# A change to a kernel

A Trainium2 kernel in raw Bass. Each change is traced through the code before it is run; then its result is given, and at the end why.

## The inputs

From the reference program:

~~~python
D_MODEL = 1024
BATCH = 1
SEQ = 128
DEPTH = 2
DEC_BATCH = 1
DEC_SEQ = 512
PAST_LEN = 128
GRID_W = 64
HEAD_DIM = 64
N_Q_HEADS = 8
N_KV_HEADS = 2
Q_PER_KV = N_Q_HEADS // N_KV_HEADS
ATTN_W = N_Q_HEADS * HEAD_DIM
KV_W = N_KV_HEADS * HEAD_DIM
WINDOW = 128
BLOCK = 128
ATTN_SCALE = 0.125
ROPE_THETA = 10000.0
NEG = -1e30
RWKV_HEADS = 4
RWKV_W = RWKV_HEADS * HEAD_DIM
DECAY_RANK = 64
ICLR_RANK = 64
GATE_RANK = 128
SHIFT_WIDTH = 3
DECAY_SCALE = 0.6065306597126334
GN_EPS = 64e-5
RWKV_IN_W = 3 * RWKV_W + GATE_RANK + 2 * DECAY_RANK + 2 * ICLR_RANK
RWKV_SPLITS = (RWKV_W, 2 * RWKV_W, 3 * RWKV_W, 3 * RWKV_W + GATE_RANK,
               3 * RWKV_W + GATE_RANK + 2 * DECAY_RANK)
FNET_GROUPS = 4
FNET_W = FNET_GROUPS * HEAD_DIM
MIX_W = ATTN_W + RWKV_W + FNET_W
IN_W = ATTN_W + 2 * KV_W + RWKV_IN_W + FNET_W
IN_SPLITS = (ATTN_W, ATTN_W + KV_W, ATTN_W + 2 * KV_W, ATTN_W + 2 * KV_W + RWKV_IN_W)
D_FF = -(-8 * D_MODEL // (3 * 256)) * 256
RMS_EPS = 1e-6
~~~

The reference program's inputs, by name, type and shape:

~~~text
x_prompt: float32 [1, 128, 1024]
x_sample: float32 [1, 512, 1024]
cache_k: float32 [1, 2, 128, 2, 64]
cache_v: float32 [1, 2, 128, 2, 64]
state_rwkv: float32 [1, 2, 2, 4, 64, 64]
c: float32 [1, 1024]
c_ctx: float32 [1024]
w_ada: float32 [2, 1024, 6144]
b_ada: float32 [2, 6144]
norm_mix_g: float32 [2, 1024]
norm_ffn_g: float32 [2, 1024]
w_in: float32 [2, 1024, 2176]
w_out: float32 [2, 1024, 1024]
attn_sink: float32 [2, 8]
rwkv_shift_w: float32 [2, 3, 1152]
rwkv_w0: float32 [2, 2, 256]
rwkv_w_up: float32 [2, 2, 64, 256]
rwkv_a0: float32 [2, 2, 256]
rwkv_a_up: float32 [2, 2, 64, 256]
rwkv_g_up: float32 [2, 128, 256]
rwkv_k_k: float32 [2, 256]
rwkv_k_a: float32 [2, 256]
rwkv_r_k: float32 [2, 4, 64]
rwkv_ln_g: float32 [2, 256]
rwkv_ln_b: float32 [2, 256]
ffn_w_in: float32 [2, 1024, 5632]
ffn_w_out: float32 [2, 2816, 1024]
norm_final_g: float32 [1024]
~~~

## The kernel

This version passes the check below. Parts that the changes do not touch are left out, as marked.

~~~python
import math
import numpy as np
import concourse.bass as bass
from concourse import mybir
from contextlib import ExitStack
D = 1024
NC_ = 128
NL = 512
T = NL + NC_
DEPTH = 2
KT = D // 128
DFF = 2816
# ... lines 13 to 15 left out
CH = 64
NCH = T // CH
LCH = NL // CH
DECAY = 0.6065306597126334
# ... lines 20 to 33 left out
PR_ADA, PR_NMIX, PR_NFFN, PR_SHIFT, PR_W0, PR_A0, PR_KK, PR_KA, PR_RK, PR_LNG, PR_LNB = (
    0, 48, 56, 64, 91, 95, 99, 101, 103, 105, 107)
NPR = 109
# ... lines 37 to 58 left out
SIDE = ((0, "rw", 0), (0, "ada", 4))
# ... lines 60 to 65 left out
    for i, (_, kind, _) in enumerate(CHUNKS):
# ... lines 67 to 82 left out
UNITS = split_units()
# ... lines 84 to 139 left out
NPAIR = sum(len(g) for g in GROUPS)
def chain_steps(group):
    per_chain = {}
    for p, ht, d, t in group:
# ... lines 144 to 160 left out
        for p, ht, d, t in group:
            if g in (0, CTX_GROUP, 3):
                cur[(ht, d)] = (0, None)
        for (p, ht, d, t, hf, ck) in chain_steps(group):
# ... lines 165 to 179 left out
    def __init__(self, sem, per_layer, primed=0):
        self.sem, self.per, self.made, self.primed = sem, per_layer, 0, primed
# ... lines 182 to 184 left out
    def upto(self, l, n):
        assert l * self.per + n + self.primed > 0
        return l * self.per + n + self.primed
# ... lines 188 to 193 left out
        self.eng, self.sem, self.n = eng, sem, 0
    def after(self, ins):
        self.n += 1
        ins.then_inc(self.sem, 1)
        self.eng.wait_ge(self.sem, self.n)
def build(nc, I, O):
# ... lines 200 to 204 left out
    MUL, ADD, SUB, MAX = ALU.mult, ALU.add, ALU.subtract, ALU.max
    ctx = ExitStack()
    with ctx:
        def sb(name, shape):
            return ctx.enter_context(nc.sbuf_tensor(name, shape, f32))
        signals = {}
        def sig(name, per, primed=0):
            s = Signal(ctx.enter_context(nc.semaphore(name)), per, primed)
            signals[name] = s
            return s
        def sem(name):
            return ctx.enter_context(nc.semaphore(name))
        x = sb("x", [128, KT, T])
        ring = sb("ring", [128, SLOTS, SLOT_W])
        def over(name, shape, dt):
            with nc.sbuf_tensor(name, shape, dt) as t_:
# ... lines 221 to 230 left out
        eye64 = sb("eye64", [128, 64])
# ... lines 232 to 236 left out
        par = sb("par", [128, NPR])
# ... lines 238 to 246 left out
        omka = sb("omka", [128, 2])
# ... lines 248 to 252 left out
        back = sb("back", [128, 2, NCH])
# ... lines 254 to 264 left out
        with nc.sbuf_tensor("h", [128, KT, T], f32) as h, nc.sbuf_tensor("mix", [128, 25736], f32) as mix:
            pass
        def sbr(name, shape):
            return ctx.enter_context(nc.sbuf_tensor(name, shape, f32r))
        with ExitStack() as part:
            def sbp(name, shape):
                return part.enter_context(nc.sbuf_tensor(name, shape, f32r))
# ... lines 272 to 292 left out
        ident, swapm, onesD, ones64, mean64 = (mats[:, i, :] for i in range(5))
        def mixv(at, n):
            return mix[:, at:at + n]
        def rows(at, n):
            return mix[:, at:at + n * T].rearrange("p (a t) -> p a t", t=T)
        ush = rows(0, 9)
        qt = rows(5760, 4)
        kt = mixv(8320, T)
        vtok = mixv(8960, T)
        uf = rows(9600, 2)
        S2 = rows(S2_AT, 2)
        CC = rows(12160, 2)
        E0 = 13440
        raw = mix[:, E0:E0 + 1286].rearrange("p (a t) -> p a t", t=643)
        e01 = rows(E0, 2)
        KK = mixv(14726, T)
        rot = mixv(15366, T)
        PB = 16006
        PW = 2272
# ... lines 312 to 342 stand in the diff
        cx_table = mixv(24714, 256)
        chan_table, cos_table = mixv(22664, 512), mixv(23176, 2 * (NH + 1))
        sin_table = mixv(23690, 2 * (NH - 1))
        sums_at = (dft_rows[:, 0:2 * T].rearrange("p (a t) -> p a t", a=2), CC)
        rate_at = (uf, S2)
        mid_at = (mixv(24970, 2 * NCH).rearrange("p (d c) -> p d c", d=2), mid[:, :, :])
        end_at = (mixv(24970 + 2 * NCH, 2 * NCH).rearrange("p (d c) -> p d c", d=2), end[:, :, :])
        turned_in = mix[:, 24200:24200 + 2 * NH].rearrange("p (a t) -> p a t", a=2)
        RAW_W = 516
        Pm = mix[:, PB:PB + 6 * RAW_W].rearrange("p (m g t) -> p m g t", m=3, g=2)
# ... lines 353 to 358 stand in the diff
        a1 = ush[:, 7:9, :]
        row_of_out = (qt[:, 0, :], qt[:, 1, :], qt[:, 2, :], qt[:, 3, :],
                      ush[:, 2, :], ush[:, 3, :], uf[:, 0, :], uf[:, 1, :])
        rate = (KK, KK1)
        rate_sq = (e01[:, 0, :], rot)
# ... lines 364 to 370 stand in the diff
        grow = mix[:, 3840 + 5 * D:3840 + 6 * D]
        PS = ctx.enter_context(nc.psum_tensor("PS", [128, 8, 512], f32))
        ps = [PS[:, i, :] for i in range(8)]
# ... lines 374 to 425 left out
        scaled_ready = sig("scaled_ready", 2)
# ... lines 427 to 435 left out
        n2 = NPAIR
        s0_ps = sig("s0_ps", 4, primed=1)
        s0_sb = sig("s0_sb", 4)
        tok_ps, tok_sb = sig("tok_ps", n2), sig("tok_sb", n2)
        prod_ps, lp_sb, diag_sb, near_sb = (sig(x_, n2) for x_ in ("prod_ps", "lp_sb", "diag_sb", "near_sb"))
# ... lines 441 to 447 stand in the diff
        y_ps, y_sb = sig("y_ps", n2), sig("y_sb", n2)
# ... lines 449 to 486 left out
        def unit_weights(l, u):
            _, ck, g, nk = UNITS[u]
# ... lines 489 to 644 left out
        def _(e):
# ... lines 646 to 654 left out
            for l in range(DEPTH):
# ... lines 656 to 674 left out
                def bonus_raw(t):
                    nc.gpsimd.tensor_tensor(bon[t], ush[:, t, :], ush[:, 2 + t, :], MUL).then_inc(rk_raw(), 1)
# ... lines 677 to 682 left out
                for u in range(2, UNIT_OF[("q", 2)]):
                    weight_low(u)
                    if u in between:
                        kind, t = between[u]
                        kind(t)
                e.wait_ge(ld_rope.sem, ld_rope.upto(l, 16))
                for r in range(5):
                    weight_low(UNIT_OF[("q", 2)] + r)
                    dst = qt[:, r, 0:NL] if r < 4 else kt[:, 0:NL]
                    e.wait_ge(rot_raw.sem, rot_raw.upto(l, r + 1))
                    nc.gpsimd.tensor_tensor(dst, raw[:, r % 2, 0:NL], rope[:, 0, :], MUL).then_inc(rot_cos(), 1)
# ... lines 694 to 703 left out
                            e.dma_start(s0in[0:64, d, 64 * g:64 * g + 64],
                                        I["state_rwkv"][0, l, d, 2 * t + g]).then_inc(ld_state[t](16), 16)
# ... lines 706 to 714 stand in the diff
                                                eye64[:, :].unsqueeze(1).to_broadcast([128, 2, 64]), ADD).then_inc(
                                                    unit_sb(), 1)
# ... lines 717 to 728 left out
                def add_squares(la, which, k):
                    e.wait_ge(sq_ready.sem, sq_ready.upto(la, which * KT + k + 1))
                    nc.gpsimd.tensor_tensor(sq[:, 1, :], sq[:, 1, :], sq[:, 0, :], ADD).then_inc(sq_pair(), 1)
# ... lines 732 to 744 left out
        def _(e):
            mm = nc.tensor.matmul
            tr = nc.tensor.transpose
# ... lines 748 to 770 left out
            for l in range(DEPTH):
# ... lines 772 to 1045 left out
                def attention(first, last_pair, items_before):
# ... lines 1047 to 1073 left out
                    def values(m):
# ... lines 1075 to 1079 left out
                        tiles = key_tiles(b)
# ... lines 1081 to 1098 left out
                e.wait_ge(rot_done.sem, rot_done.upto(l, 5))
                taken(e, l, ("kvT", 0))
# ... lines 1101 to 1107 stand in the diff
                        tr(ps[7][:, 64 * d:64 * d + 64], s0in[0:64, d, :], ident[0:64, 0:64]).then_inc(s0_ps(), 1)
                def recurrence(first, last_group, items_before, pairs_before):
                    for q_ in range(2):
                        e.wait_ge(acc_free[q_].sem, acc_free[q_].upto(l, (items_before + 1 - q_) // 2))
                    e.wait_ge(o_sb.sem, o_sb.upto(l, pairs_before))
# ... lines 1113 to 1150 stand in the diff
                    for g in range(first, last_group):
                        group = GROUPS[g]
                        ng = len(group)
                        base = ng * g
# ... lines 1155 to 1157 left out
                        if g > first:
                            e.wait_ge(st_sb.sem, st_sb.upto(l, nchain[0]))
                            e.wait_ge(y_sb.sem, y_sb.upto(l, base))
# ... lines 1161 to 1178 left out
                        gx = 6 * base
                        def copied(rnd, n):
                            e.wait_ge(left_sb.sem, left_sb.upto(l, gx + (rnd - 1) * ng + n + 1))
# ... lines 1182 to 1188 stand in the diff
                            for i in range(4):
                                for n, p, there in two_:
                                    hd, far, own_, c = sides(there, i)
                                    last = mm(ps[2 * p + 1][far, c], D2T[p][own_, hd, :], D2[p][own_, 0, hd, :],
# ... lines 1193 to 1195 left out
                            for n, p, there in two_:
                                e.wait_ge(diag_sb.sem, diag_sb.upto(l, base + n + 1))
                                e.wait_ge(unit_sb.sem, unit_sb.upto(l, base + n + 1))
# ... lines 1199 to 1205 stand in the diff
                        for two_ in twos:
                            for n, p, there in two_:
                                copied(2, n)
                            for i in range(4):
                                for n, p, there in two_:
                                    hd, far, own_, c = sides(there, i)
                                    last = mm(ps[2 * p + 1][own_, c], D4I[p][far, hd, :], W_[p][far, hd, :],
                                              start=True, stop=True)
                                    if i == 3:
                                        last.then_inc(right_ps(), 1)
# ... lines 1216 to 1222 stand in the diff
                        for two_ in twos:
                            for n, p, there in two_:
                                copied(3, n)
                            for i in range(4):
                                for n, p, there in two_:
                                    hd, far, own_, c = sides(there, i)
# ... lines 1229 to 1232 left out
                            for i in range(4):
                                for n, p, there in two_:
                                    hd, far, own_, c = sides(there, i)
# ... lines 1236 to 1239 left out
                        for two_ in twos:
                            for n, p, there in two_:
                                copied(4, n)
                            for i in range(4):
                                for n, p, there in two_:
                                    hd, far, own_, c = sides(there, i)
# ... lines 1246 to 1249 left out
                            for i in range(4):
                                for n, p, there in two_:
                                    hd, far, own_, c = sides(there, i)
                                    mm(ps[2 * p][own_, 192 * hd + 128:192 * hd + 192], NT[p][far, 0, hd, :],
                                       NN[p][far, hd, :], start=True, stop=True)
                            for i in range(4):
                                for n, p, there in two_:
                                    hd, far, own_, c = sides(there, i)
# ... lines 1258 to 1261 left out
                        for two_ in twos:
                            for n, p, there in two_:
                                copied(5, n)
                            for i in range(4):
                                for n, p, there in two_:
                                    hd, far, own_, c = sides(there, i)
# ... lines 1268 to 1271 left out
                            for i in range(4):
                                for n, p, there in two_:
                                    hd, far, own_, c = sides(there, i)
# ... lines 1275 to 1278 left out
                        for two_ in twos:
                            for n, p, there in two_:
                                copied(6, n)
                            for i in range(4):
                                for n, p, there in two_:
                                    hd, far, own_, c = sides(there, i)
                                    last = mm(ps[2 * p][own_, 128 * hd:128 * hd + 128], N4I[p][far, hd, :],
                                              VV[p][far, hd, :], start=True, stop=True)
                                    if i == 3:
# ... lines 1288 to 1308 stand in the diff
                        seen = {}
                        order = y_order(group)
                        for i, (p, ht, d, t, hf, ck) in enumerate(chain_steps(group)):
# ... lines 1312 to 1314 left out
                            e.wait_ge(qmn_sb.sem, qmn_sb.upto(l, base + n + 1))
# ... lines 1316 to 1424 left out
        def _(e):
# ... lines 1426 to 1453 left out
            for l in range(DEPTH):
# ... lines 1455 to 1494 left out
                for m in range(9):
# ... lines 1496 to 1503 left out
                    act(ush[:, m, 0:TH], lat[:, 0:TH], ACT.Copy, scale=w1)
                    act(ush[:, m, TH:T], cx[:, 0:TH], ACT.Copy, scale=w1).then_inc(free(), 1)
                    if m % 2 == 1:
                        ada_rows(4 + m // 2, l)
                def lora_sigmoid(kind, t):
                    for d in range(2):
# ... lines 1510 to 1516 stand in the diff
                        act(dst[:, NL:T], cx[:, 0:NC_], ACT.Sigmoid, bias=bias).then_inc(free(), 1)
                for r, name in enumerate((("q", 0), ("q", 1), ("q", 2), ("q", 3), ("k", 0))):
# ... lines 1519 to 1521 left out
                    dst = qt[:, r, NL:T] if r < 4 else kt[:, NL:T]
# ... lines 1523 to 1528 left out
                    act(raw[:, r % 2, TH:NL], cx[:, 0:NL - TH], ACT.Copy, scale=sc).then_inc(rot_raw(), 1)
                    act(dst, cx[:, NL - TH:TH], ACT.Copy, scale=sc).then_inc(free(), 1)
                    if r == 0:
                        act(ush[:, 6, :], ush[:, 6, :], ACT.Sigmoid)
                        act(ush[:, 7, :], ush[:, 7, :], ACT.Tanh).then_inc(lora_in(), 1)
# ... lines 1534 to 1555 left out
                for t in range(2):
                    e.wait_ge(kk_raw.sem, kk_raw.upto(l, t + 1))
                    act(rate_sq[t], rate[t], ACT.Square).then_inc(kk_sq(), 1)
# ... lines 1559 to 1568 left out
                def ft2_copy(f):
                    free, lat, cx = ready(("ft2", f))
                    if f == 0:
                        taken(e, l, ("ft1", 2))
                    act(uf[:, f, 0:NH + 1], lat[:, 0:NH + 1], ACT.Identity, bias=first_row[:, f:f + 1])
# ... lines 1574 to 1585 stand in the diff
                    else:
                        act(H[:, 2:4, :], sums, ACT.Exp, scale=-DECAY).then_inc(exps_ready(), 1)
# ... lines 1588 to 1636 left out
                def recurrence(first, last_group):
                    for g in range(first, last_group):
                        group = GROUPS[g]
                        ng = len(group)
                        base = ng * g
# ... lines 1642 to 1645 left out
                        for d in range(2) if g in (0, 3) else ():
                            ht = group[0][1]
                            e.wait_ge(s0_ps.sem, s0_ps.upto(l, 2 * ht + 2))
                            ck = 0 if d == 0 else LCH - 1
                            act(St[ht][:, d, 0, :], ps[7][:, 64 * d:64 * d + 64], ACT.Copy,
                                scale=emid[:, ht, d, ck:ck + 1]).then_inc(s0_sb(), 1)
# ... lines 1652 to 1658 stand in the diff
                            e.wait_ge(left_ps.sem, left_ps.upto(l, 6 * base + (rnd - 1) * ng + n + 1))
                            if rnd > 1:
                                e.wait_ge(right_sb.sem, right_sb.upto(l, 5 * base + (rnd - 2) * ng + n + 1))
                            got = ps[2 * p][:, 0:384].rearrange("p (h s) -> p h s", h=2)
                            if rnd == 1:
                                act(SQUARES[p], PS[:, 2 * p:2 * p + 2, 0:128], ACT.Copy).then_inc(left_sb(), 1)
# ... lines 1665 to 1667 left out
                            elif rnd <= 5:
                                act(NV[p], got, ACT.Copy).then_inc(left_sb(), 1)
# ... lines 1670 to 1680 left out
                        for rnd in range(1, 7):
                            for n in range(ng):
# ... lines 1683 to 1690 stand in the diff
                            weight_high(NPROJ)
                recurrence(0, CTX_GROUP)
# ... lines 1693 to 1698 left out
                for t in range(2):
                    post_taken(e, l, ("mean", t))
                    act(e01[:, t, :], ush[:, 2 + t, :], ACT.Square).then_inc(ysq_ready(), 1)
# ... lines 1702 to 1741 left out
                def sum_high(q):
                    hi, lo, full = fast_in(q)
# ... lines 1744 to 1839 left out
        def _(e):
# ... lines 1841 to 1907 left out
            for l in range(DEPTH):
# ... lines 1909 to 1941 left out
                for m in range(9):
# ... lines 1943 to 1949 left out
                    V.scalar_tensor_tensor(ush[:, m, NL:T], r_[:, 515:643], wr, ush[:, m, NL:T], MUL,
                                           ADD).then_inc(conv_out(), 1)
                def rope_row(r):
                    e.wait_ge(swap_ps.sem, swap_ps.upto(l, r + 1))
                    dst = qt[:, r, 0:NL] if r < 4 else kt[:, 0:NL]
                    e.wait_ge(rot_done.sem, rot_done.upto(l, r))
                    V.tensor_tensor(rot[:, 0:NL], ps[6 + r % 2], rope[:, 1, :], MUL).then_inc(swap_read(), 1)
# ... lines 1957 to 1962 stand in the diff
                    sums, rates = sums_at[t], rate_at[t]
# ... lines 1964 to 1972 stand in the diff
                        V.tensor_tensor_scan(sums[:, 0, :], reset[:, :], rates[:, 0, :], 0.0, MUL, ADD)
                    elif step == "backward":
                        own.after(V.tensor_tensor_scan(sums[:, 1, :], reset[:, :], rates[:, 1, :], 0.0, MUL, ADD))
                    elif step == 1:
                        V.tensor_copy(end_[:, 0, :].unsqueeze(2), c0[:, :, 63:64])
                        V.tensor_copy(mid_[:, 0, :].unsqueeze(2), c0[:, :, 31:32])
# ... lines 1979 to 1989 left out
                    elif step == 5:
# ... lines 1991 to 1993 left out
                        V.tensor_copy(dec[:, t, 1, 0:1], eend[:, 1, 0:1])
# ... lines 1995 to 2022 stand in the diff
                    V.reciprocal(rate_sq[t][:, 0:QW], rate_sq[t][:, 0:QW]).then_inc(kk_inv(), 1)
                def rate_scale(t):
                    free, lat, cx = ready(("kinv", t))
                    V.tensor_tensor(rate[t][:, 0:NL], rate[t][:, 0:NL], lat[:, :], MUL)
                    V.tensor_tensor(rate[t][:, NL:T], rate[t][:, NL:T], cx[:, 0:NC_], MUL).then_inc(free(), 1)
# ... lines 2028 to 2051 left out
                def attention(first, last_pair, between):
# ... lines 2053 to 2081 left out
                    for m in range(first, last_pair + 3):
# ... lines 2083 to 2088 left out
                        if m - first in between:
                            kind, step = between[m - first]
# ... lines 2091 to 2113 left out
                def recurrence(first, last_group):
                    for g in range(first, last_group):
                        group = GROUPS[g]
                        ng = len(group)
                        base = ng * g
                        if g == 0:
                            prep(1, 5)
                            prep(1, 6)
                        def factors(n):
# ... lines 2123 to 2129 stand in the diff
                                            near[:, d, 0:2, :].unsqueeze(2).to_broadcast([128, 2, 2, 64]),
                                            MUL).then_inc(near_sb(), 1)
                        def right_copy(rnd, n):
                            p = group[n][0]
                            e.wait_ge(right_ps.sem, right_ps.upto(l, 5 * base + (rnd - 2) * ng + n + 1))
                            got = ps[2 * p + 1][:, 0:128].rearrange("p (h t) -> p h t", h=2)
                            if rnd in (4, 5):
                                V.tensor_tensor({4: NT, 5: N2T}[rnd][p],
                                                got.unsqueeze(1).to_broadcast([128, 2, 2, 64]),
                                                near[:, 0, 2:4, :].unsqueeze(2).to_broadcast([128, 2, 2, 64]),
                                                ADD).then_inc(right_sb(), 1)
                            elif rnd in (2, 6):
                                V.tensor_tensor((D4I if rnd == 2 else N4I)[p], got,
                                                eye64[:, :].unsqueeze(1).to_broadcast([128, 2, 64]),
                                                ADD).then_inc(right_sb(), 1)
                            else:
                                V.tensor_copy(Y_[p], got).then_inc(right_sb(), 1)
# ... lines 2147 to 2170 left out
                        def chain_factors(n):
                            p, ht, d, t = group[n]
                            e.wait_ge(qmn_ps.sem, qmn_ps.upto(l, base + n + 1))
                            c = slice(128 * t, 128 * t + 128)
                            two = PS[:, 2 * p:2 * p + 2, :]
# ... lines 2176 to 2182 stand in the diff
                        for n in range(2):
                            chain_factors(n)
# ... lines 2185 to 2187 left out
                        for i, (p, ht, d, t, hf, ck) in enumerate(steps):
                            if i in factors_at(g):
                                chain_factors(factors_at(g)[i])
                            if needs_state(ck, d):
                                slot, need = PLAN[(ht, g, d, ck)]
                                e.wait_ge(st_ps.sem, st_ps.upto(l, nchain[0] + 1))
                                e.wait_ge(qmn_sb.sem, qmn_sb.upto(l, base + [q[0] for q in group].index(p) + 1))
                                V.scalar_tensor_tensor(St[ht][:, d, 1 - slot, :], ps[2 * p + 1 - hf][:, 256:320],
                                                       dec[:, ht, d, ck:ck + 1], MN[:, p, 1, hf, :], MUL,
                                                       ADD).then_inc(st_sb(), 1)
# ... lines 2198 to 2202 left out
                            e.wait_ge(y_ps.sem, y_ps.upto(l, base + n + 1))
# ... lines 2204 to 2208 left out
                            else:
                                e.wait_ge(y_sb.sem, y_sb.upto(l, base + n))
                                V.tensor_tensor(yc, yc, yp, ADD).then_inc(y_sb(), 1)
# ... lines 2212 to 2395 left out
def tables():
# ... lines 2397 to 2409 left out
    i, t = p[:, None] % CH, np.arange(CH)[None, :]
    same = (i // SUB_CH) == (t // SUB_CH)
# ... lines 2412 to 2418 stand in the diff
    nf[:, :, 3] = (i == t)[:, None, :]
    out["t_near"] = nf
    i, t = p[:, None], p[None, :]
    am = np.zeros((128, 5, 128), np.float32)
    am[:, 1] = np.where(t >= i, 0.0, -1e30)
    am[:, 3] = np.where(t <= i, 0.0, -1e30)
# ... lines 2425 to 2439 left out
    q, at = np.arange(1, NH + 1), np.arange(NH + 1)
# ... lines 2441 to 2453 left out
def kernel(**inputs):
# ... lines 2455 to 2458 left out
    arrays, I, O = {}, {}, {}
# ... lines 2460 to 2462 left out
        I[name] = nc.dram_tensor("in_" + name, a.shape, f32, kind="ExternalInput").ap()
    for name, shape in OUTS:
        O[name] = nc.dram_tensor("out_" + name, shape, f32, kind="ExternalOutput").ap()
# ... lines 2466 to 2468 left out
~~~

## The check

Each version is built for the chip and then run in the instruction-level simulator with its race detector on. The run must end, and the outputs must be finite and agree with the reference within bounds. A version can fail by a data race, a semaphore race, a deadlock, NaN or inf, wrong values, a read of memory that it has not written, or a refusal by the build. The simulator fills memory that was never written with NaN and refuses most reads of bytes that still belong to an earlier tile. The race detector takes semaphore waits and drains, with what follows from them, as order. Queue order serves between TensorE's matmuls and transposes, except in the row-tile case below; on another engine it does not order a compute instruction's write after an earlier compute instruction's read, whatever the distance. It also counts as data races, when nothing orders them, two engines on one PSUM bank and 32-partition quadrant, reads included; two matmuls from different row tiles of one tiling mode into one bank and quadrant; and two Pool instructions in which different Q7 cores both read or both write the same 16 partitions, the cores being counted from each operand's start partition. A wait on an engine's compute instruction covers its earlier compute instructions. Most reads of SBUF or PSUM bytes last written under another tensor's name are refused, padding included.

## Change 1, to the kernel above

~~~diff
--- before.py
+++ after.py
@@ -312,31 +312,37 @@
         pb = [PB + PW * p for p in range(4)]
         KK1 = mixv(25736 - T, T)
         assert pb[3] + 2176 <= 25736 - T
-        TOK = [mix[:, b:b + 512].rearrange("p (a t) -> p a t", a=4) for b in pb]
+        TOK = [mix[:, b:b + 640] for b in pb]
+        KB = [[mix[:, b + 256 * ck:b + 256 * ck + 128] for ck in range(2)] for b in pb]
+        VU = [[mix[:, b + 384 + 128 * ck:b + 512 + 128 * ck] for ck in range(2)] for b in pb]
         def heads(at):
             return [mix[:, b + at:b + at + 128].rearrange("p (h t) -> p h t", h=2) for b in pb]
         def pure_and_unit(at):
             return [mix[:, b + at:b + at + 256].rearrange("p (a h t) -> p a h t", a=2, h=2) for b in pb]
-        FAR_NEAR = [mix[:, b + 1280:b + 2560].rearrange("p (a s) -> p a s", a=2)[:, :, 0:128].rearrange(
+        FAR_NEAR = [mix[:, b + 1408:b + 2688].rearrange("p (a s) -> p a s", a=2)[:, :, 0:128].rearrange(
             "p a (h t) -> p a h t", h=2) for b in pb]
-        FAR, D1 = heads(1280), heads(1920)
-        E1D, D2T, D4I, W_, Y_ = heads(512), heads(640), heads(1920), heads(1536), heads(1664)
-        W1 = heads(640)
-        SQUARES = [mix[:, b + 640:b + 640 + 1536].rearrange("p (a s) -> p a s", a=2)[:, :, 0:128] for b in pb]
-        D2 = pure_and_unit(1408)
-        NV = [mix[:, b + 1280:b + 1664].rearrange("p (h s) -> p h s", h=2) for b in pb]
+        FAR, D1 = heads(1408), heads(2048)
+        D2T, D4I, W_, Y_ = heads(768), heads(2048), heads(1664), heads(1792)
+        E1D = [mix[:, b + 1792:b + 2048].rearrange("p (h c t) -> p h c t", h=2, c=2) for b in pb]
+        W1 = heads(768)
+        SQUARES = [mix[:, b + 768:b + 768 + 1536].rearrange("p (a s) -> p a s", a=2)[:, :, 0:128] for b in pb]
+        D2 = pure_and_unit(1536)
+        NV = [mix[:, b + 1408:b + 1792].rearrange("p (h s) -> p h s", h=2) for b in pb]
         VV, NN = [v[:, :, 0:128] for v in NV], [v[:, :, 128:192] for v in NV]
-        NT, N2T, N4I = pure_and_unit(1792), pure_and_unit(512), heads(2048)
-        LP = [mix[:, b + 768:b + 1280].rearrange("p (h a t) -> p h a t", h=2, a=4) for b in pb]
-        UG = [mix[:, b + 1536:b + 1792].rearrange("p (h a t) -> p h a t", h=2, a=2) for b in pb]
-        Qt = [mix[:, b + 1792:b + 1920].rearrange("p (c t) -> p c t", c=2) for b in pb]
-        tA, tK, tB, tV = range(4)
-        KA, KR, BA, BR = range(4)
+        NT, N2T, N4I = pure_and_unit(1920), pure_and_unit(640), heads(2048)
+        LP = [mix[:, b + 896:b + 1408].rearrange("p (h c a t) -> p h c a t", h=2, c=2, a=2) for b in pb]
+        G_ = heads(128)
+        Qt = [mix[:, b + 1920:b + 2048].rearrange("p (c t) -> p c t", c=2) for b in pb]
+        PA, PR = range(2)
         def a_w1_and_far(p, r, hd):
-            at = pb[p] + 64 * hd
+            at = pb[p] + 128 + 64 * hd
             return mix[r, at:at + 1920].rearrange("p (a t) -> p a t", t=640)[:, :, 0:64]
-        def b_and_br(p, r, hd):
-            at, step = pb[p] + 256 + 64 * hd, 704 + 192 * hd
+        def g_and_u(p, ck):
+            at, step = pb[p] + 128, 256 + 128 * ck
+            return mix[rows_of[1 - ck], at:at + 2 * step].rearrange("p (a s) -> p a s", a=2)[:, :, 0:128].rearrange(
+                "p a (h t) -> p h a t", h=2)
+        def b_and_br(p, r, hd, ck):
+            at, step = pb[p] + 256 * ck + 64 * hd, 960 + 192 * hd - 128 * ck
             return mix[r, at:at + 2 * step].rearrange("p (a t) -> p a t", t=step)[:, :, 0:64]
         rope = mix[:, PB:PB + 1024].rearrange("p (a t) -> p a t", a=2)
         Z = mix[:, PB:PB + 1536].rearrange("p (a t) -> p a t", a=3)
@@ -353,6 +359,7 @@
         PT = mix[:, PB + 6 * RAW_W:PB + 6 * RAW_W + 4096].rearrange("p (m c g t) -> p m c g t", m=4, c=4, g=2)
         dg = mix[:, PB + 6 * RAW_W + 4096:PB + 6 * RAW_W + 4608].rearrange("p (m g t) -> p m g t", m=2, g=2)
         inv_row = mixv(PB + 6 * RAW_W + 4608, 256).rearrange("p (m t) -> p m t", m=2)
+        rows_of = (slice(0, 64), slice(64, 128))
         stout = ush[0:64, 7, 0:512].rearrange("p (h a t) -> p h a t", h=2, a=2)
         h1 = rows(S2_AT, 8)
         sq = ush[:, 4:6, :]
@@ -364,7 +371,18 @@
         bon = (late[:, 2696:2696 + T], BN1[:, :])
         vraw = raw[:, 1, 0:T]
         bonus_row = (ush[:, 0, :], BN1[:, :])
-        row_of = ((h, 0, 2, 4, 6), (h1, 0, 2, 6, 4))
+        row_of = (h, h1)
+        keys_of = [rows_[:, 4:8, :].rearrange("p a t -> p (a t)") for rows_ in row_of]
+        new_keys, old_keys = [[v.rearrange("p (q c t) -> p q c t", c=4, t=CH)[:, :, cut, :] for v in keys_of]
+                              for cut in (slice(0, 4, 3), slice(1, 3))]
+        alpha = (mixv(17600, 2 * T).rearrange("p (a t) -> p a t", a=2), a1)
+        def keys_at(ht, d, t, ck):
+            at = 256 * (d * T // 128 + t) + 128 * ck
+            return keys_of[ht][:, at:at + 128]
+        def a_and_r(ht, d, t, ck, hs):
+            at, step = d * T + 128 * t + 64 * (1 - ck), 2 * T + 64 * (2 * ck - 1)
+            return row_of[ht].rearrange("p a t -> p (a t)")[hs, at:at + 2 * step].rearrange(
+                "p (a s) -> p a s", a=2)[:, :, 0:64]
         xin = mix[:, 0:5 * D].rearrange("p (a t) -> p a t", a=5)
         crow = mix[0:16, 5 * D:5 * D + 128]
         xo = mix[:, 3840:3840 + 5 * D].rearrange("p (a t) -> p a t", a=5)
@@ -441,7 +459,7 @@
         left_ps, left_sb = sig("left_ps", 6 * n2), sig("left_sb", 6 * n2)
         right_ps, right_sb = sig("right_ps", 5 * n2), sig("right_sb", 5 * n2)
         unit_sb = sig("unit_sb", n2)
-        ug_ps, ug_sb = sig("ug_ps", n2), sig("ug_sb", n2)
+        ug_ps, ug_sb = sig("ug_ps", n2), sig("ug_sb", 2 * n2)
         qmn_ps, qmn_sb = sig("qmn_ps", n2), sig("qmn_sb", n2)
         nstep = sum(1 for g in GROUPS for s in chain_steps(g) if needs_state(s[5], s[2]))
         st_ps, st_sb = sig("st_ps", nstep), sig("st_sb", nstep)
@@ -706,9 +724,9 @@
                 def unit_diagonals(g):
                     for n, (p, ht, d, t) in enumerate(GROUPS[g]):
                         e.wait_ge(lp_sb.sem, lp_sb.upto(l, 4 * g + n + 1))
-                        nc.gpsimd.tensor_tensor(E1D[p], LP[p][:, :, BA, :],
-                                                eye64[:, :].unsqueeze(1).to_broadcast([128, 2, 64]), ADD).then_inc(
-                                                    diag_sb(), 1)
+                        nc.gpsimd.tensor_tensor(E1D[p], LP[p][:, :, :, PA, :],
+                                                eye64[:, :].unsqueeze(1).unsqueeze(1).to_broadcast([128, 2, 2, 64]),
+                                                ADD).then_inc(diag_sb(), 1)
                     for n, (p, ht, d, t) in enumerate(GROUPS[g]):
                         e.wait_ge(left_sb.sem, left_sb.upto(l, 24 * g + n + 1))
                         nc.gpsimd.tensor_tensor(D2[p][:, 1, :, :], D2[p][:, 0, :, :],
@@ -1101,7 +1119,6 @@
                 e.wait_ge(par_ready.sem, par_ready.upto(l, 1))
                 attention(0, NATT_A, ITEM_AT[("out", 0)])
                 nchain = [0]
-                rows_of = (slice(0, 64), slice(64, 128))
                 def state_in(ht):
                     e.wait_ge(ld_state[ht].sem, ld_state[ht].upto(l, 64))
                     for d in range(2):
@@ -1113,38 +1130,36 @@
                     halves = [(hd, ck, rows_of[ck], rows_of[1 - ck]) for hd in range(2) for ck in range(2)]
                     def products(g, n):
                         p, ht, d, t = GROUPS[g][n]
-                        H, A_, R_, K_, B_ = row_of[ht]
                         e.wait_ge(tok_sb.sem, tok_sb.upto(l, 4 * g + n + 1))
-                        tiles = [(hd, rows_of[hd], rows_of[ck], rows_of[1 - ck],
-                                  slice(128 * t + 64 * ck, 128 * t + 64 * ck + 64)) for ck in range(2) for hd in range(2)]
-                        for hd, hs, cs, os, c in tiles:
-                            mm(ps[2 * p + hd][cs, 128:256], H[hs, B_ + d, c], H[hs, d:d + 3:2, c], start=True, stop=True)
-                        for hd, hs, cs, os, c in tiles:
-                            mm(ps[2 * p + hd][cs, 256:320], H[hs, A_ + d, c], H[hs, B_ + d, c], start=True, stop=True)
-                        for hd, hs, cs, os, c in tiles:
-                            last = mm(ps[2 * p + hd][cs, 0:128], H[hs, K_ + d, c], H[hs, d:d + 3:2, c], start=True, stop=True)
+                        tiles = [(hd, rows_of[hd], ck, rows_of[1 - ck]) for ck in range(2) for hd in range(2)]
+                        for hd, hs, ck, os in tiles:
+                            mm(ps[2 * p + hd][:, 128 * ck:128 * ck + 128], keys_at(ht, d, t, ck)[hs, :],
+                               a_and_r(ht, d, t, ck, hs), start=True, stop=True)
+                        for hd, hs, ck, os in tiles:
+                            last = mm(ps[2 * p + hd][os, 256:320], a_and_r(ht, d, t, ck, hs)[:, 0, :],
+                                      keys_at(ht, d, t, ck)[hs, 64 * (1 - ck):64 * (2 - ck)], start=True, stop=True)
                         last.then_inc(prod_ps(), 1)
                     def token_tiles(g, n):
                         p, ht, d, t = GROUPS[g][n]
-                        H, A_, R_, K_, B_ = row_of[ht]
                         if g in (0, 3) and p == 3:
                             e.wait_ge(s0_sb.sem, s0_sb.upto(l, 2 * ht + 2))
                         if g == 3 and p == 3:
                             e.wait_ge(fin_sb.sem, fin_sb.upto(l, 1))
                         c = slice(128 * t, 128 * t + 128)
                         b0, b1 = ps[2 * p], ps[2 * p + 1]
-                        tr(b0[:, 256:384], H[:, A_ + d, c], ident)
-                        tr(b0[:, 384:512], H[:, K_ + d, c], ident)
-                        tr(b1[:, 256:384], H[:, B_ + d, c], ident)
+                        tr(b0[:, 384:512], keys_at(ht, d, t, 0), ident)
+                        tr(b1[:, 0:128], row_of[ht][:, d, c], ident)
+                        tr(b1[:, 128:256], keys_at(ht, d, t, 1), ident)
+                        tr(b1[:, 256:384], ush[:, 4 + ht, c], ident)
                         tr(b1[:, 384:512], ush[:, 4 + ht, c], ident).then_inc(tok_ps(), 1)
                     def squares(g, n):
                         p = GROUPS[g][n][0]
                         e.wait_ge(near_sb.sem, near_sb.upto(l, 4 * g + n + 1))
                         for hd, ck, cs, os in halves:
-                            mm(ps[2 * p + 1][cs, 64 * hd:64 * hd + 64], LP[p][cs, hd, BA, :], D1[p][cs, hd, :],
+                            mm(ps[2 * p + 1][os, 64 * hd:64 * hd + 64], LP[p][os, hd, ck, PA, :], D1[p][os, hd, :],
                                start=True, stop=True)
                         for hd, ck, cs, os in halves:
-                            last = mm(ps[2 * p][cs, 64 * hd:64 * hd + 64], D1[p][cs, hd, :], LP[p][cs, hd, BA, :],
+                            last = mm(ps[2 * p][os, 64 * hd:64 * hd + 64], D1[p][os, hd, :], LP[p][os, hd, ck, PA, :],
                                       start=True, stop=True)
                         last.then_inc(left_ps(), 1)
                     ahead_ = 0
@@ -1182,7 +1197,7 @@
                         twos = [[(n, group[n][0], n % 2) for n in two_] for two_ in ((0, 1), (2, 3))]
                         def sides(there, i):
                             hd, ck, cs, os = halves[i]
-                            return hd, (os if there else cs), cs, slice(64 * hd, 64 * hd + 64)
+                            return hd, (cs if there else os), os, slice(64 * hd, 64 * hd + 64)
                         for two_ in twos:
                             for n, p, there in two_:
                                 copied(1, n)
@@ -1199,7 +1214,7 @@
                             for i in range(4):
                                 for n, p, there in two_:
                                     hd, far, own_, c = sides(there, i)
-                                    last = mm(ps[2 * p][far, c], D2[p][own_, 1, hd, :], E1D[p][own_, hd, :],
+                                    last = mm(ps[2 * p][far, c], D2[p][own_, 1, hd, :], E1D[p][own_, hd, halves[i][1], :],
                                               start=True, stop=True)
                                     if i == 3:
                                         last.then_inc(left_ps(), 1)
@@ -1216,7 +1231,8 @@
                             for i in range(4):
                                 for n, p, there in two_:
                                     hd, far, own_, c = sides(there, i)
-                                    last = mm(ps[2 * p][own_, c], LP[p][own_, hd, KA, :], TOK[p][own_, tV, c],
+                                    hd, ck, cs, os = halves[i]
+                                    last = mm(ps[2 * p][own_, c], LP[p][cs, hd, ck, PA, :], VU[p][ck][cs, c],
                                               start=True, stop=True)
                                     if i == 3:
                                         last.then_inc(left_ps(), 1)
@@ -1288,21 +1304,16 @@
                                         last.then_inc(ug_ps(), 1)
                         def quads(n):
                             p, ht, d, t = group[n]
-                            e.wait_ge(ug_sb.sem, ug_sb.upto(l, base + n + 1))
-                            tiles = [(rows_of[hd], hd, ps[2 * p + ck], rows_of[ck], slice(64 * hd, 64 * hd + 64))
+                            e.wait_ge(ug_sb.sem, ug_sb.upto(l, 2 * (base + n + 1)))
+                            tiles = [(rows_of[hd], hd, ck, ps[2 * p + ck], rows_of[1 - ck], slice(64 * hd, 64 * hd + 64))
                                      for hd in range(2) for ck in range(2)]
-                            for o, hd, b, r, ho in tiles:
-                                mm(b[o, 0:128], UG[p][r, hd, 0, :], b_and_br(p, r, hd), start=True, stop=True)
-                            for o, hd, b, r, ho in tiles:
-                                mm(b[o, 128:192], TOK[p][r, tK, ho], TOK[p][r, tV, ho], start=True, stop=False)
-                            for o, hd, b, r, ho in tiles:
-                                mm(b[o, 128:192], TOK[p][r, tB, ho], UG[p][r, hd, 1, :], start=False, stop=True)
-                            for o, hd, b, r, ho in tiles:
-                                mm(b[o, 192:256], TOK[p][r, tV, ho], LP[p][r, hd, KR, :], start=True, stop=False,
-                                   skip_group_check=True)
-                            for o, hd, b, r, ho in tiles:
-                                last = mm(b[o, 192:256], UG[p][r, hd, 1, :], LP[p][r, hd, BR, :], start=False,
-                                          stop=False, skip_group_check=True)
+                            for o, hd, ck, b, os, ho in tiles:
+                                mm(b[o, 0:128], G_[p][os, hd, :], b_and_br(p, os, hd, ck), start=True, stop=True)
+                            for o, hd, ck, b, os, ho in tiles:
+                                mm(b[o, 128:192], KB[p][ck][:, ho], VU[p][ck][:, ho], start=True, stop=True)
+                            for o, hd, ck, b, os, ho in tiles:
+                                last = mm(b[o, 192:256], VU[p][ck][:, ho], LP[p][:, hd, ck, PR, :], start=True, stop=False,
+                                          skip_group_check=True)
                             last.then_inc(qmn_ps(), 1)
                         for n in range(2):
                             quads(n)
@@ -1510,7 +1521,7 @@
                         free, lat, cx = ready((kind, t, d))
                         at = (PR_W0 if kind == "w" else PR_A0) + 2 * d + t
                         bias = par[:, at:at + 1]
-                        dst = rate_at[t][:, d, :] if kind == "w" else h[:, 6 + d, :] if t == 0 else a1[:, d, :]
+                        dst = rate_at[t][:, d, :] if kind == "w" else alpha[t][:, d, :]
                         if (kind, t) == ("a", 1):
                             ready((kind, t, 1))
                         act(dst[:, 0:NL], lat[:, :], ACT.Sigmoid, bias=bias)
@@ -1574,12 +1585,12 @@
                     act(uf[:, f, NH + 1:NL], cx[:, 128:127 + NH], ACT.Copy)
                     act(uf[:, f, NL:T], cx[:, 0:128], ACT.Copy).then_inc(free(), 1)
                 def prep_exp(t, part):
-                    H, sums = row_of[t][0], sums_at[t]
+                    H, sums = row_of[t], sums_at[t]
                     if part == 0:
                         e.wait_ge(cum_ready.sem, cum_ready.upto(l, t + 1))
                         if t == 1:
                             e.wait_ge(ar_done.sem, ar_done.upto(l, 1))
-                        act(H[:, 4:6, :], sums, ACT.Exp, scale=DECAY)
+                        act(H[:, 0:2, :], sums, ACT.Exp, scale=DECAY)
                         act(emid[:, t, :, :], mid_at[t], ACT.Exp, scale=-DECAY)
                         act(back[:, :, :], mid_at[t], ACT.Exp, scale=DECAY)
                         act(eend[:, :, :], end_at[t], ACT.Exp, scale=-DECAY)
@@ -1652,7 +1663,7 @@
                         def tokens(n):
                             p = group[n][0]
                             e.wait_ge(tok_ps.sem, tok_ps.upto(l, base + n + 1))
-                            act(TOK[p].rearrange("p (b a) t -> p b (a t)", b=2), PS[:, 2 * p:2 * p + 2, 256:512],
+                            act(TOK[p], PS[:, 2 * p:2 * p + 2, :].rearrange("p b t -> p (b t)")[:, 384:1024],
                                 ACT.Copy).then_inc(tok_sb(), 1)
                         def left_copy(rnd, n):
                             p = group[n][0]
@@ -1683,8 +1694,9 @@
                                 left_copy(rnd, n)
                         for n, (p, ht, d, t) in enumerate(group):
                             e.wait_ge(ug_ps.sem, ug_ps.upto(l, base + n + 1))
-                            act(UG[p].rearrange("p h a t -> p (h a t)"), ps[2 * p][:, 0:256],
-                                ACT.Copy).then_inc(ug_sb(), 1)
+                            for ck in range(2):
+                                act(g_and_u(p, ck), ps[2 * p][rows_of[1 - ck], 0:256].rearrange(
+                                    "p (h a t) -> p h a t", h=2, a=2), ACT.Copy).then_inc(ug_sb(), 1)
                         if g == 3:
                             row_split(ROW_EARLY[2])
                             row_split(ROW_EARLY[3])
@@ -1957,6 +1969,8 @@
                     e.wait_ge(swap_read.sem, swap_read.upto(l, r + 1))
                     e.wait_ge(rot_cos.sem, rot_cos.upto(l, r + 1))
                     V.tensor_tensor(dst, dst, rot[:, 0:NL], ADD).then_inc(rot_done(), 1)
+                def by_pair(v):
+                    return v.rearrange("p (q c t) -> p q c t", c=2, t=CH)
                 def chunks(v):
                     return v.rearrange("p a (c t) -> p (a c) t", t=CH)
                 def prep(t, step):
@@ -1964,9 +1978,9 @@
                     c0, c1 = (sums[:, d, :].rearrange("p (c t) -> p c t", t=CH) for d in range(2))
                     mid_, end_ = mid_at[t], end_at[t]
                     n = NCH
-                    H, A_, R_, K_, B_ = row_of[t]
-                    a_, k_ = (h[:, 6:8, :], sums) if t == 0 else (a1, h1[:, 6:8, :])
-                    by_chunk = rate[t].rearrange("p (c t) -> p c t", t=CH)
+                    H, a_ = row_of[t], alpha[t]
+                    grown = H[:, 0:2, :]
+                    by_chunk = by_pair(rate[t])
                     if step == "forward":
                         taken(e, l, ("w", t, 0))
                         taken(e, l, ("w", t, 1))
@@ -1995,28 +2009,32 @@
                         own.after(V.tensor_tensor(dec[:, t, 1, 1:n], eend[:, 1, 1:n], emid[:, t, 1, 0:n - 1], MUL))
                         V.tensor_copy(dec[:, t, 1, LCH:LCH + 1], eend[:, 1, LCH:LCH + 1])
                     elif step == 6:
-                        own.after(V.tensor_scalar(k_, a_, par[:, PR_KA + t:PR_KA + t + 1], omka[:, t:t + 1], MUL, ADD))
+                        own.after(V.tensor_tensor(a_, a_, grown, MUL))
                     elif step == 7:
-                        own.after(V.tensor_tensor(k_, k_, ush[:, 2 + t:3 + t, :].to_broadcast([128, 2, T]), MUL))
+                        own.after(V.tensor_scalar(grown, grown, omka[:, t:t + 1], None, MUL))
                     elif step == 8:
-                        own.after(V.tensor_tensor(a_, a_, H[:, 4:6, :], MUL))
+                        own.after(V.scalar_tensor_tensor(grown, a_, par[:, PR_KA + t:PR_KA + t + 1], grown, MUL, ADD))
                     elif step == 9:
-                        own.after(V.tensor_tensor(H[:, K_:K_ + 2, :], H[:, 4:6, :], k_, MUL))
+                        for d in range(2):
+                            own.after(V.tensor_tensor(new_keys[t][:, 5 * d:5 * d + 5], by_pair(grown[:, d, :]),
+                                                      by_pair(ush[:, 2 + t, :]), MUL))
                     elif step == 10:
-                        last = V.scalar_tensor_tensor(H[:, B_:B_ + 2, :], a_, -1.0,
-                                                      rate[t].unsqueeze(1).to_broadcast([128, 2, T]), MUL, MUL)
+                        for d in range(2):
+                            last = V.scalar_tensor_tensor(old_keys[t][:, 5 * d:5 * d + 5], by_pair(a_[:, d, :]), -1.0,
+                                                          by_chunk, MUL, MUL)
                         last.then_inc(scaled_ready(), 1)
                         e.wait_ge(scaled_ready.sem, scaled_ready.upto(l, t + 1))
                     elif step == 11:
                         for d, (to, of, at, edge) in enumerate(((slice(1, CH), slice(0, CH - 1), slice(1, CH), 0),
                                                                 (slice(0, CH - 1), slice(1, CH), slice(0, CH - 1), CH - 1))):
-                            out = H[:, A_ + d, :].rearrange("p (c t) -> p c t", t=CH)
-                            full = H[:, R_ + d, :].rearrange("p (c t) -> p c t", t=CH)
-                            V.tensor_tensor(out[:, :, to], full[:, :, of], by_chunk[:, :, at], MUL)
-                            own.after(V.tensor_tensor(out[:, :, edge:edge + 1], back[:, d, :].unsqueeze(2),
-                                                      by_chunk[:, :, edge:edge + 1], MUL))
+                            out = by_pair(H[:, d, :])[:, :, ::-1, :]
+                            full = by_pair(H[:, 2 + d, :])
+                            V.tensor_tensor(out[:, :, :, to], full[:, :, :, of], by_chunk[:, :, :, at], MUL)
+                            own.after(V.tensor_tensor(out[:, :, :, edge:edge + 1],
+                                                      back[:, d, :].rearrange("p (q c) -> p q c", c=2).unsqueeze(3),
+                                                      by_chunk[:, :, :, edge:edge + 1], MUL))
                     elif step == 12:
-                        V.tensor_tensor(H[:, R_:R_ + 2, :], H[:, R_:R_ + 2, :],
+                        V.tensor_tensor(H[:, 2:4, :], H[:, 2:4, :],
                                         ush[:, t:t + 1, :].to_broadcast([128, 2, T]), MUL).then_inc(ar_done(), 1)
                 def rate_inverse(t):
                     taken(e, l, ("kk", t))
@@ -2123,7 +2141,7 @@
                             p, ht, d, t = group[n]
                             e.wait_ge(prod_ps.sem, prod_ps.upto(l, base + n + 1))
                             two = PS[:, 2 * p:2 * p + 2, :]
-                            V.tensor_tensor(LP[p].rearrange("p h a t -> p h (a t)"), two[:, :, 0:256],
+                            V.tensor_tensor(LP[p].rearrange("p h c a t -> p h (c a t)"), two[:, :, 0:256],
                                             masks[:, d, :].unsqueeze(1).to_broadcast([128, 2, 256]),
                                             MUL).then_inc(lp_sb(), 1)
                             V.tensor_tensor(FAR_NEAR[p], two[:, :, 256:320].unsqueeze(1).to_broadcast([128, 2, 2, 64]),
@@ -2176,7 +2194,7 @@
                             V.tensor_tensor(MN[:, p, 0, :, :], two[:, :, 0:64],
                                             eye64[:, :].unsqueeze(1).to_broadcast([128, 2, 64]), ADD)
                             V.tensor_tensor(Qt[p], two[:, :, 64:128],
-                                            row_of[ht][0][:, 2 + d, c].rearrange("p (c t) -> p c t", c=2), ADD)
+                                            row_of[ht][:, 2 + d, c].rearrange("p (c t) -> p c t", c=2), ADD)
                             V.tensor_tensor(MN[:, p, 1, :, :], two[:, :, 128:192],
                                             dec[:, ht, d, 2 * t:2 * t + 2].unsqueeze(2).to_broadcast([128, 2, 64]),
                                             MUL).then_inc(qmn_sb(), 1)
@@ -2412,7 +2430,9 @@
     m = np.zeros((128, 2, 4, CH), np.float32)
     m[:, 0, 0], m[:, 0, 1], m[:, 0, 2], m[:, 0, 3] = i < t, i <= t, same & (i < t), i <= t
     m[:, 1, 0], m[:, 1, 1], m[:, 1, 2], m[:, 1, 3] = i > t, i >= t, same & (i > t), i >= t
-    out["t_masks"] = m.reshape(128, 2, 4 * CH)
+    lower = (p < CH)[:, None, None, None]
+    keys, own_ = m[:, :, 0:2], m[:, :, 2:4]
+    out["t_masks"] = np.concatenate([np.where(lower, keys, own_), np.where(lower, own_, keys)], axis=2).reshape(128, 2, 4 * CH)
     nf = np.zeros((128, 2, 4, CH), np.float32)
     nf[:, 0, 0], nf[:, 0, 1] = ~same & (i > t), same & (i > t)
     nf[:, 1, 0], nf[:, 1, 1] = ~same & (i < t), same & (i < t)
~~~

### Trace

1. Hunks in order.
   - Layout: `TOK` becomes 640 flat columns with views `KB` and `VU`. `FAR_NEAR`, `D1`, `D2`, `LP`, `NT`, `NV`, `Qt` shift. `E1D` moves to 1792:2048, `G_` to 128, `UG` goes.
   - `rows_of` is hoisted and `row_of` is redefined; `keys_of`, `alpha`, `keys_at` and `a_and_r` are new.
   - `ug_sb` counts 2 per item.
   - Pool: `E1D` is built for both chunks.
   - TensorE: `products`, `token_tiles`, `squares`, `sides`, rounds 2 and 3, and `quads`.
   - ScalarE: `lora_sigmoid` target, `prep_exp`, `tokens`, UG copies.
   - VectorE: `prep` steps 6 to 12, the LP view, `Qt`. The mask table is rebuilt.

2. Key layout. `keys_of` flattens rows 4:8 into 2560 columns, q=10, c=4, t=64. `slice(0, 4, 3)` picks c=0,3 and `slice(1, 3)` picks 1,2. One pair is therefore K0,B0,B1,K1. `keys_at(d=1,t=4,ck=1)` starts at 256*9+128=2432 and ends at 2560, the last column. Does ck=1 find B in the right half? `64*(1-ck)` gives 0:64, which is B1; for ck=0 it gives 64:128, B0. It does.

3. `a_and_r`. A is written through `[:, :, ::-1, :]`, so chunk ck sits at position 1-ck. The start is d*T+128t+64(1-ck). With T=640, d=1, t=4, ck=0 it is 1216; the step is 1280-64=1216, so R is read at 2432 = 3*640+512, chunk 0 of row 3. For ck=1 the start is 1152 and the step 1344, giving 2496, chunk 1. Correct.

4. Products. For ck=0 partitions 0:64 hold K rows and 64:128 hold B rows; for ck=1 it is reversed. The mask table has `lower` taking (keys, own) and upper taking (own, keys), in c,a order, matching `LP` as h,c,a,t. Row tile hd writes only bank 2p+hd, so no two row tiles share a bank. The second product writes rows `os`, where B lives, and `squares` reads `LP` and `D1` at `os`. Consistent.

5. `token_tiles`. b0[384:512] and b1[0:512] are written, and the copy takes flat columns 384:1024, all of them covered. Columns 0:128 are KB[0], 128:256 transposed A, 256:384 KB[1], then V twice. Does b1[0:128] destroy the state transposes in ps[7]? For p=3 in g 0 and 3 the wait on `s0_sb` at 2*ht+2 comes first. For later groups, `st_sb` and `y_sb` waits are printed at g > first; the calls that run ahead are left out, but products into columns 0:256 need the banks as free as this does.

6. SBUF spans within one p: TOK 0:640, N2T 640:896, W1/D2T 768:896, LP 896:1408, NV 1408:1792, D2 1536:1792, W_ 1664:1792, Y_ 1792:1920, NT 1920:2176, D1/D4I/N4I 2048:2176. `FAR_NEAR` slices to b+2688; for p=3, 22822+2688=25510, under 25736, and the bytes used end at 2176, below the 2272 pitch.
   - N4I now overlaps NT's unit half. N4I waits round 6 `right_ps`; the NT reads lie in the block after `copied(4)`, before that on TensorE, whose matmuls complete in program order. Closed.
   - E1D overlaps Y_, NT pure and Qt. Y_ waits round 3 `right_ps`, behind the round 2 read of E1D. In the next group E1D waits `lp_sb`, hence `prod_ps`, which follows the previous group's y matmuls that read Qt. Closed.

7. In-place G and U. `g_and_u` starts at 128 with step 256+128ck, giving 384 or 512, the V copies. It writes rows 1-ck only. V at rows ck stays, so `VU[ck]` holds V on one half and U on the other, matching K and B in `KB[ck]` and `LP`. Transposed A is overwritten after `ug_ps`, behind its TensorE readers. Two acts per item give 2*(base+n+1) on `ug_sb`; the new width 2*n2 agrees.

8. `b_and_br`: for ck=1, hd=1, 320 plus 960+192-128=1024 gives 1344. LP's PR at h=1,c=1 is 896+256+128+64=1344. For ck=0, hd=0 it is 960. Right. `a_w1_and_far`: 128, 768, 1408, equal to A, W1, FAR.

9. Row tiles. Round 3 reads rows cs and writes rows os of ps[2p], ck=0 to 64:128 and ck=1 to 0:64: one bank, different quadrants. The previous round's writes into that bank finish before `copied(2, n)` passes. In `quads` bank 2p+ck always sees row tile 1-ck, then full 128-row matmuls, which are another mode. The 192:256 group starts last and remains open for y, as before; the full-K sum replaces the two accumulating halves.

10. `prep` arithmetic. Step 6 makes a*g; step 7 g*omka; step 8 a*g*ka+g*omka, which is g times the old k factor. Step 9 multiplies by the key; step 10 gives -a*g*rate. Same quantities. Steps 6 to 9 each end in `own.after`, and step 10 waits `scaled_ready`; step 11 overwrites `grown` only after that, and step 12 follows step 11's `own.after`. Step 6 reads `H[:, 0:2]` now, earlier than old step 8. Is the exp finished? Step 5 already uses `eend`, which ScalarE writes after that exp, so a wait covering `eend` covers the exp; the wait line itself is left out.

11. `alpha[0]` at 17600..18880 lies above `Z` (ends 17542) but inside `Pm` (16006..19102). Does attention overwrite it while prep(0) needs it? The schedule of prep(0) against attention and the location of `dft_rows` are left out; no printed line shows an overlap in time. For t=1, `h1[:, 0:2]` would be the `rate_at` rows if `S2_AT` is 10880; ScalarE writes there after `cum_ready`, which follows the scans.

12. Operands. `E1D` on Pool uses SBUF only. The reversed pair axis is a negative step in a later dim of a VectorE write; the Trainium skill describes only dim 0 as restricted to one row step, and steps of -1 are admitted in a VectorE mode. `tensor_scalar` with `None` as second scalar is an ordinary single-operation form.

13. Forecast: the layouts, masks and signal counts agree throughout. The riskiest new access is E1D over Qt, closed by `prod_ps` behind the y matmuls. `alpha[0]` rests on omitted scheduling and stays the main residual doubt. A pass is expected.

Verdict before the run: it passes the check (chance of passing: 75 in 100).

### Result

The version passed the check. It also gave the right result on a Trainium2 chip.

## Why change 1 passed

A near version failed with a data race:

~~~text
RaceCondition: Single-core race (core 0)
READ(mix) without proper synchronization with prior op WRITE(mix) which is DVE instruction #315, but this READ is only synchronized with DVE instructions through #313.
Prior Instruction I-21504 : DVE TensorScalarPtr out=[dt.float32@mix_set+14784:[[25736, 128], [256, 5], [1, 128]]] in=[dt.float32@mix_set+5120:[[25736, 128], [1, 640]], -1, dt.float32@mix_set+25096:[[25736, 128], [1, 640]]] op0=AluOpType.mult reverse0=False op1=AluOpType.mult reverse1=False apply_transpose=False is_tensor_scalar_addr=False is_scalar_tensor_tensor=True is_tensor_tensor_scan=False negate_second_output=False  update:S[scaled_ready]++1
[cut]
~~~

From that version to this one:

~~~diff
--- before.py
+++ after.py
@@ -309,8 +309,8 @@
         rot = mixv(15366, T)
         PB = 16006
-        PW = 2304
-        pb = [25736 - T + PW * (p - 4) for p in range(4)]
+        PW = 2272
+        pb = [PB + PW * p for p in range(4)]
         KK1 = mixv(25736 - T, T)
-        assert pb[0] >= 15366 + NL
+        assert pb[3] + 2176 <= 25736 - T
         TOK = [mix[:, b:b + 640] for b in pb]
         KB = [[mix[:, b + 256 * ck:b + 256 * ck + 128] for ck in range(2)] for b in pb]
@@ -330,5 +330,5 @@
         NV = [mix[:, b + 1408:b + 1792].rearrange("p (h s) -> p h s", h=2) for b in pb]
         VV, NN = [v[:, :, 0:128] for v in NV], [v[:, :, 128:192] for v in NV]
-        NT, N2T, N4I = pure_and_unit(1920), pure_and_unit(640), heads(2176)
+        NT, N2T, N4I = pure_and_unit(1920), pure_and_unit(640), heads(2048)
         LP = [mix[:, b + 896:b + 1408].rearrange("p (h c a t) -> p h c a t", h=2, c=2, a=2) for b in pb]
         G_ = heads(128)
~~~

The place most easily broken is the lower edge of the packed slots. The reported write starts at 14784 with five runs of 128 at step 256, so its last run is 15808:15936. It is step 10's `old_keys[1]` write for d=1: the inputs are `a1[:, 1]` at 5120 and `KK1` at 25096. Its start, less 3904, puts `h1` at 10880:16000.

The near version's `pb` put slot 0 at 15880, over the last 120 columns of `h1`. Its assert guarded only `15366 + NL` = 15878, not `h1`. The reported write covers 56 of those columns, the start of `TOK[0]` and `KB[0][0]`. The other access is cut, but the message says it is a read not ordered after that write; the two versions differ only in where the slot views stand, so it must be a read of slot 0.

Here `pb = [PB + PW * p for p in range(4)]` starts slot 0 at 16006, six columns past `h1`. `PW = 2272` and `heads(2048)` make four slots fit: the last slot's used columns end at 22822+2176=24998, below `KK1` at 25096.

`N4I` then shares bytes with `NT`'s unit half. Its write waits on `right_ps` round 6, issued after the round-4 `NT` block. The TensorE page of the Trainium skill states that matmuls complete in program order. The deciding rule is the checker's: a write and a read of the same bytes by compute instructions of two engines need a wait or drain, or what follows from them, to order them.

The trace in hindsight. The forecast was right. Step 6 decided most: it closed `N4I` over `NT` and checked the slot's top edge. It never compared `pb[0]` = 16006 with the end of `h1` at 16000, the margin whose loss broke the near version. Step 5's run-ahead claim, step 6's and step 13's claim that `prod_ps` follows the earlier `Qt` readers, step 10's exp wait and step 11's schedule rest on left-out lines. The pass settles those doubts for the simulated schedule, and the chip gave the right result. The message's 14784 confirms step 11's `S2_AT` of 10880.

To carry over. When per-slot buffers are repacked in one shared tensor, check both outer edges of the slots against every neighbouring view still being written, including views based elsewhere such as `h1`, as well as the overlaps inside a slot.
